# A change to a kernel

A Trainium2 kernel in raw Bass. Each change is traced through the code before it is run; then its result is given, and at the end why.

## The inputs

From the reference program:

~~~python
D_MODEL = 1024
BATCH = 1
SEQ = 256
DEPTH = 2
GRID_W = 64
CTX_LEN = 256
NA_HEADS = 8
NA_HEAD_DIM = 64
NA_WIDTH = NA_HEADS * NA_HEAD_DIM
NA_KR_MAX = 8
NA_KC = 16
SC_WIDTH = D_MODEL - NA_WIDTH
SC_CONV_W = 3
IN_WIDTH = 3 * NA_WIDTH + 3 * SC_WIDTH
CONF_CONV_W = 31
N_EXPERTS = 16
N_GROUPS = 4
EXPERTS_PER_GROUP = N_EXPERTS // N_GROUPS
TOP_K = 2
EXPERT_FF = 512
N_EVEN = (DEPTH + 1) // 2
N_ODD = DEPTH // 2
EPS = 1e-6
kernel_name = "hybrid_natten_shortconv_conformer_grouped_moe_dit"
SPLITS = [NA_WIDTH, 2 * NA_WIDTH, 3 * NA_WIDTH, 3 * NA_WIDTH + SC_WIDTH, 3 * NA_WIDTH + 2 * SC_WIDTH]
_drawn_inputs = setup_inputs
def setup_inputs(seed: int = 0) -> dict:
    key = jax.random.key(seed)
    ks = iter(jax.random.split(key, 32))
    nrm = lambda shape, s: jax.random.normal(next(ks), shape, jnp.float32) * s
    d = D_MODEL
    return {
        "x": nrm((BATCH, SEQ, d), 1.0),
        "c": nrm((BATCH, d), 1.0),
        "ctx": nrm((BATCH, CTX_LEN, d), 1.0),
        "c_ctx": nrm((d,), 1.0),
        "norm1_g": 1.0 + nrm((DEPTH, d), 0.02),
        "norm2_g": 1.0 + nrm((DEPTH, d), 0.02),
        "w_mod": nrm((DEPTH, d, 6 * d), 0.5 * d ** -0.5),
        "b_mod": nrm((DEPTH, 6 * d), 0.02),
        "na_w_in": nrm((N_EVEN, d, IN_WIDTH), d ** -0.5),
        "na_rpb": nrm((N_EVEN, NA_HEADS, 2 * NA_KR_MAX - 1, 2 * NA_KC - 1), 0.02),
        "sc_conv_w": nrm((N_EVEN, SC_CONV_W, SC_WIDTH), SC_CONV_W ** -0.5),
        "ab_w_out": nrm((N_EVEN, d, d), d ** -0.5),
        "cf_pw1_w": nrm((N_ODD, d, 2 * d), d ** -0.5),
        "cf_pw1_b": nrm((N_ODD, 2 * d), 0.02),
        "cf_dw_w": nrm((N_ODD, CONF_CONV_W, d), CONF_CONV_W ** -0.5),
        "cf_dw_b": nrm((N_ODD, d), 0.02),
        "cf_ln_g": 1.0 + nrm((N_ODD, d), 0.02),
        "cf_ln_b": nrm((N_ODD, d), 0.02),
        "cf_pw2_w": nrm((N_ODD, d, d), d ** -0.5),
        "cf_pw2_b": nrm((N_ODD, d), 0.02),
        "router_w": nrm((d, N_EXPERTS), d ** -0.5),
        "router_b": nrm((N_EXPERTS,), 0.01),
        "moe_w1": nrm((DEPTH, N_EXPERTS, d, EXPERT_FF), d ** -0.5),
        "moe_w3": nrm((DEPTH, N_EXPERTS, d, EXPERT_FF), d ** -0.5),
        "moe_w2": nrm((DEPTH, N_EXPERTS, EXPERT_FF, d), EXPERT_FF ** -0.5),
        "final_g": 1.0 + nrm((d,), 0.02),
    }
def setup_inputs(seed=0):
    import zlib
    import numpy as np
    out = dict(_drawn_inputs(seed))
    spreads = {}
    factors = {'na_rpb': 64.0,
     'cf_pw1_b': 5.407,
     'cf_ln_g': 16.992,
     'cf_ln_b': 7.218,
     'cf_pw2_b': 13.894,
     'final_g': 8.093}
    for name, (base, spread) in spreads.items():
        noise = np.random.default_rng([zlib.crc32(name.encode()), seed]).standard_normal(out[name].shape)
        drawn = base * np.exp(spread * noise) if base else spread * noise
        out[name] = __import__('jax').numpy.asarray(drawn.astype(out[name].dtype))
    for name, factor in factors.items():
        out[name] = (out[name] * factor).astype(out[name].dtype)
    return out
~~~

## The kernel

This version passes the check below. Parts that the changes do not touch are left out, as marked.

~~~python
from contextlib import ExitStack
import concourse.bass as bass
from concourse import mybir
F32 = mybir.dt.float32
F32R = mybir.dt.float32r
I32 = mybir.dt.int32
ALU = mybir.AluOpType
ACT = mybir.ActivationFunctionType
AX = mybir.AxisListType
P = 128
D = 1024
KC = D // P
SEQ = 256
CTX = 256
NT = SEQ // P
# ... lines 16 to 26 left out
GROUPS = 4
PER_GROUP = EXPERTS // GROUPS
# ... lines 29 to 31 left out
LOOPS = (GROUPS, GROUPS - 1)
PICKS = GROUPS - 1 + PER_GROUP
# ... lines 34 to 40 left out
W_GROUP = PER_GROUP * W_EXPERT
MODS = 12
QUAD = 32
QW = D // 4
C_ID, C_TRI, C_ROW = 0, P, 2 * P
C_SLOT = C_ROW + TILES * P
C_MASK = C_SLOT + TILES
C_PRIO = C_MASK + GRID_W
# ... lines 49 to 55 stand in the diff
SHIFTS = 4
STEPS = (TAPS + SHIFTS - 1) // SHIFTS
REP = SEQ + SHIFTS * (STEPS - 1)
UPAD = SEQ + 32
BA, BB, BC, BY, BT, BX = (0, 2), (1, 3), 3, 4, 6, 7
def expert_order():
    out = []
    for e in range(PER_GROUP):
        out += [(e, "w1"), (e, "w3")]
        if e:
            out.append((e - 1, "w2"))
    return out + [(PER_GROUP - 1, "w2")]
def first_stream():
# ... lines 69 to 74 left out
    def among(name_cols, mods_, per):
# ... lines 76 to 81 left out
        for i, u in enumerate(units):
# ... lines 83 to 85 left out
            out.append(u)
# ... lines 87 to 121 left out
PER = {
# ... lines 123 to 125 left out
    "gathered": (lambda L: 1, lambda L: 4 * L),
# ... lines 127 to 139 left out
SPILL_SEMS = ("gathered", "xg_rounded", "xg_rest", "w_rounded", "w_used", "unit_done", "silu_set", "hid_set", "hid_T", "hidT_rounded", "hidT_rest",
              "y_scaled", "y_rounded", "y_rest", "scattered", "x_added")
HEAD = 2
AFTER_LOOP = {"y_scaled": 10, "y_rounded": 10, "y_rest": 10, "scattered": 36, "x_added": 36, "gathered": 8, "xg_rounded": 16,
              "xg_rest": 16, "picked": 0, "spread_T": 0, "spread_set": 0}
ONE_WIDE = {"y_scaled": 5, "y_rounded": 5, "y_rest": 5, "scattered": 4, "x_added": 4, "gathered": 3, "xg_rounded": 6,
            "xg_rest": 6, "picked": NT * PER_GROUP, "spread_T": 3, "spread_set": 3}
class Turn:
    def __init__(self, L, g, sems, spill=None, spill_raw=None, after=None):
        self.L, self.g, self.sems, self.spill, self.spill_raw, self.after = L, g, sems, spill, spill_raw, after or {}
    def wait(self, eng, name, k):
        if name in self.after:
            eng.wait_ge(self.sems[name], self.after[name] + k)
            return
        per, base = (f(self.L) for f in PER[name])
        if self.spill is None:
            eng.wait_ge(self.sems[name], self.g * per + (base + k))
        elif k <= 0:
            eng.wait_ge(self.sems[name], GROUPS * per + base + k)
        else:
            eng.wait_ge(self.spill[name], k)
    def sem(self, name):
        return (self.sems if self.spill is None else self.spill)[name]
    def loaded(self, eng, j):
        u = MOE_U[self.L] + j
        if self.spill is None:
            eng.wait_ge(self.sems["raw_in"][u % RAW], self.g * (16 * W_GROUP // RAW) + 16 * (u // RAW + 1))
        else:
            eng.wait_ge(self.spill_raw[u % RAW], 16 * (j // RAW + 1))
    def loaded_sem(self, j):
        u = MOE_U[self.L] + j
# ... lines 171 to 177 stand in the diff
        def sem(name):
            return stack.enter_context(nc.semaphore(name))
        raw = sb("raw", [P, RAW, UNIT])
        whi = sb("whi", [P, SPL, UNIT], F32R)
        wlo = sb("wlo", [P, SPL, UNIT], F32R)
        xres = sb("xres", [P, NT, D])
        mods_at = nc.sbuf_base
        mods = sb("mods", [P, 6 * D])
        keep_at = nc.sbuf_base
        g2keep = sb("g2keep", [P, D])
        mrow = sb("mrow", [P, 2, QW])
        bmr_at = nc.sbuf_base
        bmr = sb("bmr", [P, 6, QW])
        gnr = sb("gnr", [P, 3, QW])
        cst = sb("cst", [P, C_N])
        ones = sb("ones", [P, P])
        cols = sb("cols", [P, R_N])
        wq = sb("wq", [P, D // QUAD, STEPS])
        rw = sb("rw", [P, KC, EXPERTS])
# ... lines 197 to 202 stand in the diff
        sb("arena", [P, room // 4])
        def at(name, shape, kb, dt=F32, base=None):
            n = 4
            for s in shape[1:]:
                n *= s
            where = (arena if base is None else base) + int(kb * 1024)
            assert base is not None or int(kb * 1024) + n <= room, (name, kb, room)
            return nc.alloc_sbuf_tensor_at(name, shape, dt, offset=where)
# ... lines 211 to 237 left out
        htok = at("htok", [P, NT, D], 0)
# ... lines 239 to 247 left out
        pick = at("pick", [P, NT, PICKS * P], 8)
        spread_of = at("spread_of", [P, PER_GROUP, SEQ], 46, F32R)
        spread = at("spread", [P, SEQ], 51, F32R)
        posB = at("posB", [P, SEQ], 52)
        gspill = at("gspill", [P, PER_GROUP], 53.5)
        gturn = at("gturn", [P, GROUPS, PER_GROUP], 53.5625)
        gate_of = at("gate_of", [P, PER_GROUP], 53.75)
        diag = at("diag", [P, NT, P], 54)
        rt = at("rt", [P, 14, NT, EXPERTS], 55)
        junk = at("junk", [P, NT, D], 16)
        pairs = at("pairs", [P, 2, NT * GROUPS, PER_GROUP ** 2], 57.5)
# ... lines 259 to 264 stand in the diff
                at("yhi3", [P, D], 0, F32R, base=keep_at))
        y_lo = (ylo, at("ylo1", [P, D], 8, F32R, base=mods_at), at("ylo2", [P, D], 16, F32R, base=mods_at),
                at("ylo3", [P, D], 0, F32R, base=bmr_at))
        fThi = at("fThi", [P, KC, SEQ], 0, F32R)
        fTlo = at("fTlo", [P, KC, SEQ], 8, F32R)
        uT = at("uT", [P, KC, UPAD], 16)
        pbB = at("pbB", [P, D], 25)
        sg = at("sg", [P, 2, SEQ], 29)
# ... lines 273 to 275 left out
        dg = at("dg", [P, 2, SHIFTS, STEPS, QUAD], 34)
# ... lines 277 to 284 left out
        ps = stack.enter_context(nc.psum_tensor("ps", [P, 8, HALF], F32))
        ident = cst[:, C_ID:C_ID + P]
# ... lines 287 to 317 left out
        h_set = sem("h_set")
# ... lines 319 to 327 left out
        spread_set = sem("spread_set")
# ... lines 329 to 339 left out
        a_rounded = sem("a_rounded")
        a_rest = sem("a_rest")
        x_mixed = sem("x_mixed")
        vec = sem("vec")
        routed = sem("routed")
        pick_set = sem("pick_set")
        route_pe = sem("route_pe")
        route_act = sem("route_act")
# ... lines 348 to 353 stand in the diff
        hid_set = sem("hid_set")
        hid_T = sem("hid_T")
        hidT_rounded = sem("hidT_rounded")
        hidT_rest = sem("hidT_rest")
        y_scaled = sem("y_scaled")
        y_rounded = sem("y_rounded")
        y_rest = sem("y_rest")
        scattered = sem("scattered")
# ... lines 362 to 380 left out
        sems = {"w_rounded": w_rounded, "w_used": w_used, "unit_done": unit_done, "xg_rounded": xg_rounded,
# ... lines 382 to 384 left out
                "gathered": gathered, "picked": sem("picked"), "spread_T": sem("spread_T"),
                "spread_set": sem("wide_spread_set")}
# ... lines 387 to 405 left out
        def _(eng):
# ... lines 407 to 427 left out
            def load_turn(tn, first):
                for j in range(W_GROUP):
# ... lines 430 to 435 left out
                    table = {"w1": moe_w1, "w3": moe_w3, "w2": moe_w2}[name]
                    src = table[tn.L, bass.ds(first + e, 1)]
# ... lines 438 to 478 left out
            def replicate(ch):
# ... lines 480 to 482 left out
                for s in range(SHIFTS // 2):
                    for g in range(SHIFTS):
                        eng.dma_start(urep[s * QUAD:(s + 1) * QUAD, ch % 3, g, :],
                                      uT[g * QUAD:(g + 1) * QUAD, ch, s:s + REP]).then_inc(rep_in[ch % 3], 16)
# ... lines 487 to 498 left out
        def _(eng):
# ... lines 500 to 505 left out
            def quads(tile):
                return tile[0:P:QUAD]
# ... lines 508 to 511 left out
            def mod_move(v):
                eng.wait_ge(mod_row, v - 1)
                eng.dma_start(mod_scratch[v].rearrange("(q n) -> q n", q=4),
                              mrow[0:P:QUAD, v % 2, :]).then_inc(mod_out[v % 2], 16)
            def mod_fill(v, dst):
                eng.wait_ge(mod_out[v % 2], 16 * (v // 2))
                eng.dma_start(dst, mod_scratch[v].partition_broadcast(P)).then_inc(mod_in[v], 16)
# ... lines 519 to 522 left out
            nc.gpsimd.tensor_copy(dwsort[:].rearrange("j (g s c) -> j g s c", s=SHIFTS, c=QUAD),
                                  dwst[:].rearrange("j (s g c) -> j g s c", s=SHIFTS, c=QUAD)).then_inc(dw_sorted, 1)
            eng.wait_ge(rpb_in, 16 * HEADS)
            eng.wait_ge(tensor_unit, 2 * KC)
            eng.dma_start(bias_scratch, rpbt[:].unsqueeze(1).broadcast_to([HEADS * 7, GRID_W, P])).then_inc(rpb_out, 16)
            def load_bias(h):
                for t in range(NT):
                    for half in range(2):
                        src = bass.AP(tensor=bias_scratch.tensor, offset=(h * 7 + 3 - 2 * t - half) * GRID_W * P + GRID_W - 1,
# ... lines 532 to 538 left out
            for h in range(HEADS):
                eng.wait_ge(bias_in[h], 64)
                full = bias[:, h].rearrange("p t (r c) -> p (t r) c", r=ROWS)
                mask = cst[:, C_MASK:C_MASK + GRID_W].unsqueeze(1).broadcast_to([P, NT * ROWS, GRID_W])
                nc.gpsimd.tensor_tensor(full, full, mask, ALU.add).then_inc(bias_masked, 1)
            for v in range(2, 5):
                mod_move(v)
            eng.wait_ge(scores, 2 * HEADS)
            for v in range(2, 5):
                mod_fill(v, mods[:, v * D:(v + 1) * D])
            mod_move(5)
            eng.dma_start(quads(bmr[:]), b_mod[1].rearrange("(v q n) -> q v n", v=6, q=4)).then_inc(mod_bias_in, 16)
            mod_fill(5, g2keep[:])
# ... lines 552 to 561 stand in the diff
            mod_next(8)
            for ch in range(KC):
                eng.wait_ge(gate_set, ch + 1)
                if ch >= 3:
                    eng.wait_ge(diag_used, ch - 2)
                for s in range(SHIFTS // 2, SHIFTS):
                    for g in range(SHIFTS):
                        eng.dma_start(urep[s * QUAD:(s + 1) * QUAD, ch % 3, g, :],
                                      uT[g * QUAD:(g + 1) * QUAD, ch, s:s + REP]).then_inc(rep_soft[ch % 3], 16)
            mod_move(9)
            mod_next(9)
            mod_move(10)
            mod_next(10)
            mod_move(11)
# ... lines 576 to 581 stand in the diff
        def _(eng):
            A = nc.scalar
            def round_dense(u, n):
                eng.wait_ge(raw_in[u % RAW], 16 * (u // RAW + 1))
                if n >= SPL:
                    eng.wait_ge(w_used, n - SPL + 1)
                A.copy(whi[:, n % SPL, :], raw[:, u % RAW, :]).then_inc(w_rounded, 1)
            def round_turn(tn, j):
# ... lines 590 to 608 left out
            eng.dma_start(cst[:], consts).then_inc(consts_in, 16)
# ... lines 610 to 645 left out
            A.copy(wq[:].rearrange("p k t -> p (k t)"), ps[:, 5, 0:D // QUAD * STEPS]).then_inc(cols_set, 1)
# ... lines 647 to 697 left out
            def gate_copy(tn):
                tn.wait(eng, "spread_T", 1)
                A.copy(gate_of[:], ps[:, BX, GATES:GATES + PER_GROUP]).then_inc(tn.sem("spread_set"), 1)
            def spread_copy(tn, a):
                tn.wait(eng, "spread_T", 2 + a)
                A.copy(spread_of[:, 2 * a:2 * a + 2, :].rearrange("p e n -> p (e n)"), ps[:, BX, :]).then_inc(tn.sem("spread_set"), 1)
            def experts(L):
# ... lines 705 to 714 left out
                A.activation(rt[:, 0].rearrange("p t n -> p (t n)"), ps[:, BX, 0:NT * EXPERTS], ACT.Sigmoid).then_inc(route_act, 1)
# ... lines 716 to 732 left out
                def xg_round(g, ahead=0):
                    eng.wait_ge(gathered, g + (4 * L + 1 + ahead))
# ... lines 735 to 751 left out
                def wide_xg_round(tn, i, e):
                    tn.wait(eng, "gathered", e + i)
                    for a in range(2):
                        A.copy((xghi, xg2hi)[e % 2][:, 4 * a:4 * a + 4, :],
                               ps[:, WIDE_XG[e] + a, :].rearrange("p (k n) -> p k n", k=4)).then_inc(tn.sem("xg_rounded"), 1)
# ... lines 757 to 760 left out
                        return
                    for a in range(2):
                        cut = slice(a * HALF, (a + 1) * HALF)
                        tn.wait(eng, "y_scaled", e + 1 + a)
                        A.copy(y_hi[e][:, cut], yg[:, cut]).then_inc(tn.sem("y_rounded"), 1)
                def wide(i):
                    tn = wide_turn(i)
                    if i:
                        gate_copy(tn)
                        wide_xg_round(tn, i, 0)
                    for j in range(W_GROUP):
                        if j == 3 and i == 0:
                            gate_copy(tn)
                        for a in range(2):
                            if j == WIDE_SPREAD[a] + 7:
                                spread_copy(tn, a)
                        if j == 8 and i == 0:
                            y_round(Turn(L, GROUPS - 1, sems))
                        for e in range(PER_GROUP):
                            if j == W13[e] + 4 + 5:
                                silu_of(tn, e)
                            if j == HID_T[e] + 6:
                                hidT_round(tn, e)
                            if e and j == WIDE_GATHER[e] + 4 + e // 2 * 2:
# ... lines 785 to 797 left out
                with eng.Fori(0, LOOPS[L] - 1) as g:
                    turn(Turn(L, g, sems))
                turn(Turn(L, LOOPS[L] - 1, sems), ahead=0)
                if L == 0:
                    y_round_halves(Turn(L, GROUPS, sems))
                else:
                    xg_round(LOOPS[L])
# ... lines 805 to 807 left out
                with eng.If(over > 0):
                    if L == 0:
                        tn = spill_turn()
                        tn.wait(eng, "gathered", 1)
# ... lines 812 to 875 left out
        def _(eng):
# ... lines 877 to 913 left out
            def modulated(dst, t, shift):
                V.scalar_tensor_tensor(out=dst[:, t, :], in0=dst[:, t, :], scalar=stat[:, 0, t:t + 1], in1=shift,
                                       op0=ALU.mult, op1=ALU.add).then_inc(h_set, 1)
# ... lines 917 to 945 left out
            link(V.memset(wq[P - QUAD:P, :, STEPS - 1:STEPS], 0.0))
# ... lines 947 to 1005 left out
            for n in range(8):
# ... lines 1007 to 1013 left out
                if n == 6:
                    eng.wait_ge(mod_in[4], 16)
                    eng.wait_ge(x_mixed, 7)
                    gained(htok, 0, gain2)
            def wide_pick(i):
                for e in range(PER_GROUP):
                    for t in range(NT):
                        V.tensor_scalar(pick[:, t, (GROUPS - 1 + e) * P:(GROUPS + e) * P], cst[:, C_ROW + 1 + i * P:C_ROW + 1 + (i + 1) * P],
                                        wpos[:, t, e:e + 1], None, ALU.is_equal).then_inc(wide_turn(i).sem("picked"), 1)
            def experts(L):
                eng.wait_ge(x_mixed, 8 * (L + 1))
                gained(htok, 1, gain2)
# ... lines 1026 to 1028 left out
                for t in range(NT):
                    modulated(htok, t, mods[:, 3 * D:4 * D])
# ... lines 1031 to 1051 left out
                off = cst[:, C_OFF:C_OFF + PER_GROUP ** 2].unsqueeze(1).broadcast_to(wide)
                low = cst[:, C_LOW:C_LOW + PER_GROUP ** 2].unsqueeze(1).broadcast_to(wide)
                gsc = rt[:, RANK].rearrange("p t n -> p (t n)")[:, 0:NT * GROUPS].rearrange("p (t g) -> p t g", t=NT)
                prio = cst[:, C_PRIO:C_PRIO + GROUPS].unsqueeze(1).broadcast_to([P, NT, GROUPS])
# ... lines 1056 to 1077 left out
                number = cst[:, C_PRIO:C_PRIO + GROUPS]
# ... lines 1079 to 1099 left out
                for t in range(NT):
                    V.tensor_scalar(pick[:, t, 0:slots * P], cst[:, C_ROW:C_ROW + slots * P], rt[:, POS, t, 0:1], None, ALU.is_equal) \
                     .then_inc(pick_set, 1)
                for t in range(NT):
                    V.tensor_scalar(diag[:, t, :], ident, rt[:, POS, t, 0:1], None, ALU.mult).then_inc(pos_diag, 1)
# ... lines 1105 to 1144 left out
                def x_add(tn, i, bank=BX):
# ... lines 1146 to 1149 left out
                def set_spread(column):
                    return V.tensor_scalar(spread[:], posB[:], column, None, ALU.is_equal)
                def hid_mul(tn, e):
                    tn.wait(eng, "silu_set", e + 1)
                    tn.wait(eng, "w_used", W13[e] + 8)
                    if tn.after:
                        gate = gate_of[:, e:e + 1]
                    elif tn.spill is None:
                        at_ = tn.g * PER_GROUP + e
                        gates = gturn[:].rearrange("p t e -> p (t e)")
                        gate = gates[:, at_:at_ + 1] if isinstance(at_, int) else gates[:, bass.ds(at_, 1)]
# ... lines 1161 to 1168 left out
                def wide_select():
# ... lines 1170 to 1173 left out
                    link(V.tensor_scalar(RR0[:, 4:8], cst[:, C_PRIO:C_PRIO + GROUPS], RR1[:, 1:2], None, ALU.is_equal))
# ... lines 1175 to 1177 left out
                def wide_places():
# ... lines 1179 to 1181 left out
                    of = ps[:, BX, 0:3 * PER_GROUP]
                    link(V.scalar_tensor_tensor(out=wpos[:], in0=of[:, 0:2 * PER_GROUP].rearrange("p (t e) -> p t e", t=NT), scalar=1.0,
                                                in1=wsel[:, 0], op0=ALU.add, op1=ALU.mult))
                    wide_pick(0)
                    link(V.tensor_scalar(RR0[:, 0:4], of[:, 2 * PER_GROUP:3 * PER_GROUP], P + 0.5, None, ALU.is_gt))
                    link(V.tensor_reduce(RR0[:, 8:9], RR0[:, 0:4], AX.X, ALU.max))
                    V.tensor_copy(flag[:, 0:1], RR0[:, 8:9]).then_inc(flag_set, 1)
                def turn(tn, first=HEAD, ahead=HEAD, prepare=False):
                    looped = tn.spill is None
                    for j in range(first, W_GROUP):
                        if prepare and j == 10:
                            wide_select()
                        if prepare and j == WIDE_PREFIX + 8:
# ... lines 1195 to 1205 left out
                        if looped:
# ... lines 1207 to 1209 left out
                            if j == SCATTER[3] + 6:
                                at_ = tn.g + C_SLOT
                                column = cst[:, at_:at_ + 1] if isinstance(at_, int) else cst[:, bass.ds(at_, 1)]
                                set_spread(column).then_inc(vec, 1)
# ... lines 1214 to 1222 left out
                def wide_xg_rest(tn, i, e):
                    for a in range(2):
                        tn.wait(eng, "xg_rounded", 2 * (e - 1 + i) + a + 1)
                        V.tensor_tensor((xglo, xg2lo)[e % 2][:, 4 * a:4 * a + 4, :],
                                        ps[:, WIDE_XG[e] + a, :].rearrange("p (k n) -> p k n", k=4),
# ... lines 1228 to 1242 left out
                        return
                    for a in range(2):
                        cut = slice(a * HALF, (a + 1) * HALF)
                        tn.wait(eng, "y_rounded", e + 1 + a)
                        V.tensor_tensor(y_lo[e][:, cut], yg[:, cut], y_hi[e][:, cut], ALU.subtract).then_inc(tn.sem("y_rest"), 1)
                def wide(i):
                    tn = wide_turn(i)
                    last = Turn(L, GROUPS - 1, sems)
# ... lines 1251 to 1256 stand in the diff
                                xg_remainder(GROUPS - 1)
                            if j == 5:
                                y_scale(last)
                            if j == 9:
                                y_remainder(last)
                        for e in range(PER_GROUP):
                            if j == W13[e] + 8 + 5:
                                if e == 0:
                                    tn.wait(eng, "spread_set", 1)
# ... lines 1266 to 1279 left out
                    hidT_remainder(tn, PER_GROUP - 1)
                    for e in range(2, PER_GROUP):
                        wide_y_scale(tn, e)
                        wide_y_rest(tn, e)
                    for k in range(4):
                        x_add(tn, k, LAST_BANKS[k])
                begin = Turn(L, 0, sems)
                for j in range(HEAD):
# ... lines 1288 to 1293 stand in the diff
                link(V.tensor_reduce(gturn[:, 0:LOOPS[L], :], by_slot[:, 0:LOOPS[L], :].rearrange("p t (g e) -> p t e g", e=PER_GROUP), AX.X, ALU.add))
                if L == 0:
                    link(V.tensor_scalar(rt[:, RR, 0, 0:GROUPS], cnt[:, 2 * GROUPS:3 * GROUPS], P + 0.5, None, ALU.is_gt))
                    link(V.tensor_reduce(rt[:, RR, 1, 0:1], rt[:, RR, 0, 0:GROUPS], AX.X, ALU.add))
                    link(V.tensor_tensor(rt[:, RR, 0, 4:8], rt[:, RR, 0, 0:GROUPS], cst[:, C_PRIO:C_PRIO + GROUPS], ALU.mult))
                    link(V.tensor_reduce(rt[:, RR, 1, 1:2], rt[:, RR, 0, 4:8], AX.X, ALU.add))
                    link(V.tensor_scalar(rt[:, RR, 1, 2:3], rt[:, RR, 1, 0:1], float(GROUPS), None, ALU.mult))
                    link(V.tensor_tensor(rt[:, RR, 1, 1:2], rt[:, RR, 1, 2:3], rt[:, RR, 1, 1:2], ALU.subtract))
# ... lines 1302 to 1304 left out
                with eng.Fori(0, LOOPS[L] - 1) as g:
                    turn(Turn(L, g, sems))
                own[0] += LOOPS[L] - 1
                turn(Turn(L, LOOPS[L] - 1, sems), ahead=0, prepare=L == 1)
# ... lines 1309 to 1317 left out
                with eng.If(over > 0):
# ... lines 1319 to 1321 left out
                  else:
                    tn = spill_turn()
                    last.wait(eng, "x_added", 4)
                    set_spread(cst[:, C_SLOT + GROUPS:C_SLOT + GROUPS + 1]).then_inc(spread_set, 1)
# ... lines 1326 to 1363 left out
            def stack(ch):
                if ch >= 2:
                    eng.wait_ge(diag_used, ch - 1)
                full = [P, SHIFTS, STEPS, QUAD]
                one = cst[:, C_STACK:C_STACK + QUAD].unsqueeze(1).unsqueeze(1).broadcast_to(full)
# ... lines 1369 to 1402 left out
            for n in range(8):
# ... lines 1404 to 1408 left out
                if n == 6:
                    eng.wait_ge(mod_in[10], 16)
                    eng.wait_ge(x_mixed, 15)
                    gained(htok, 0, gain2)
# ... lines 1413 to 1421 left out
        def _(eng):
# ... lines 1423 to 1429 left out
            def mod_unit(bank):
                u, v, k = mod_units.pop(0)
                eng.wait_ge(raw_in[u % RAW], 16 * (u // RAW + 1))
                for q in range(4):
                    ins = T.matmul(ps[q * QUAD:(q + 1) * QUAD, bank, 0:QW], pair[:, k, :], raw[:, u % RAW, q * QW:(q + 1) * QW],
# ... lines 1435 to 1446 left out
            T.transpose(ps[:, 4, 0:R_EARLY], early[:], cst[0:R_EARLY, C_ID:C_ID + R_EARLY]).then_inc(rows_T, 1)
            eng.wait_ge(pair_set, 1)
            sources = [(hx, 0), (hx, 1), (hc, 0), (hc, 1)]
            for u in range(2 * KC):
                mod_unit(u // KC)
                n = u - KC
                if n >= 0:
# ... lines 1454 to 1460 left out
                    for k in range(4):
                        ins = T.transpose(ps[:, 4 + n % 4, k * P:(k + 1) * P], src[:, t, (4 * a + k) * P:(4 * a + k + 1) * P], ident)
                    ins.then_inc(h_T, 1)
            for b in range(2):
                eng.wait_ge(rows_copied, b + 1)
                for h in range(2):
                    ins = T.transpose(ps[:, 2, (2 * b + h) * P:(2 * b + h + 1) * P], early_rows[:, b, h * P:(h + 1) * P], ident)
# ... lines 1468 to 1471 left out
            T.transpose(ps[:, 4, 0:R_N - R_EARLY], stage[:], cst[0:R_N - R_EARLY, C_ID:C_ID + R_N - R_EARLY]).then_inc(rows_T, 1)
            for g in range(D // QUAD):
                ins = T.transpose(ps[:, 5, g * STEPS:(g + 1) * STEPS], dwsort[:, g * P:(g + 1) * P], cst[0:STEPS, C_ID:C_ID + STEPS])
# ... lines 1475 to 1570 left out
            for n in range(16 + 1):
                if n + 2 < 16:
                    score(n + 2)
                if n < 16:
# ... lines 1575 to 1577 left out
                    for q in range(4):
                        ins = T.transpose(ps[:, n % 2, q * P:(q + 1) * P], prob[:, n % 2, q * P:(q + 1) * P], ident)
# ... lines 1580 to 1593 left out
            def experts(L):
                mods_before(MOE_U[L])
                for t in range(NT):
                    eng.wait_ge(h_set, 4 * L + t + 1)
                    for a in range(2):
                        for k in range(4):
                            ins = T.transpose(ps[:, 2 * t + a, k * P:(k + 1) * P],
                                              htok[:, t, (4 * a + k) * P:(4 * a + k + 1) * P], ident)
# ... lines 1602 to 1604 left out
                for t in range(NT):
                    eng.wait_ge(hT_rounded, 8 * L + 2 * t + 2)
                    for k in range(KC):
                        ins = T.matmul(ps[:, BX, t * EXPERTS:(t + 1) * EXPERTS], hTr[:, k, t * P:(t + 1) * P], rw[:, k, :],
# ... lines 1609 to 1612 left out
                tri = cst[:, C_TRI:C_TRI + P]
# ... lines 1614 to 1618 left out
                def gather(tile, done=gathered):
                    for k in range(KC):
                        dst = ps[:, k // 4, (k % 4) * P:(k % 4 + 1) * P]
                        for t in range(NT):
                            sel = pick[:, t, bass.ds(tile * P, P)] if not isinstance(tile, int) else pick[:, t, tile * P:(tile + 1) * P]
                            ins = T.matmul(dst, htok[:, t, k * P:(k + 1) * P], sel, start=(t == 0), stop=(t == NT - 1))
                    ins.then_inc(done, 1)
                eng.wait_ge(pick_set, 2 * L + 2)
                gather(0)
                eng.wait_ge(pos_diag, 2 * (L + 1))
                for t in range(NT):
                    ins = T.matmul(ps[:, BT, t * P:(t + 1) * P], ones[:], diag[:, t, :], start=True, stop=True)
                ins.then_inc(route_pe, 1)
                eng.wait_ge(routed, 2 * L + 2)
                for tile in range(TILES if L == 0 else GROUPS - 1):
# ... lines 1634 to 1640 stand in the diff
                    chosen = lambda t: wsel[:, 0, t, :]
                    T.matmul(ps[:, BX, 0:4], tri, chosen(0), start=True, stop=True)
                    T.matmul(ps[:, BX, 4:8], tri, chosen(1), start=True, stop=False)
                    T.matmul(ps[:, BX, 4:8], ones[:], chosen(0), start=False, stop=True)
                    T.matmul(ps[:, BX, 8:12], ones[:], chosen(0), start=True, stop=False)
                    T.matmul(ps[:, BX, 8:12], ones[:], chosen(1), start=False, stop=True).then_inc(route_pe, 1)
                def wide_gates(i):
                    tn = wide_turn(i)
                    tn.wait(eng, "picked", NT * PER_GROUP)
                    if i == 0:
                        eng.wait_ge(flag_set, 3)
# ... lines 1652 to 1657 stand in the diff
                    for e in (2 * a, 2 * a + 1):
                        for t in range(NT):
                            ins = T.transpose(ps[:, BX, (e % 2) * SEQ + t * P:(e % 2) * SEQ + (t + 1) * P], of(t, e), ident)
                    ins.then_inc(tn.sem("spread_T"), 1)
                def scatter(tn, i, bank=None, halves=False):
                    t, half = i // 2, i % 2
                    if i == 0:
                        tn.wait(eng, "y_rest", 1)
# ... lines 1666 to 1669 left out
                    dst = ps[:, BX if bank is None else bank, :]
# ... lines 1671 to 1673 left out
                def transpose_hidden(tn, e):
                    tn.wait(eng, "hid_set", e + 1)
                    for k in range(FC):
                        ins = T.transpose(ps[:, BT, k * P:(k + 1) * P], hid[:, k * P:(k + 1) * P], ident)
                    ins.then_inc(tn.sem("hid_T"), 1)
                order_ = expert_order()
                def turn(tn, prepare=False, ahead=True):
                    looped = tn.spill is None
                    for j in range(W_GROUP):
# ... lines 1683 to 1687 left out
                        if prepare and j == WIDE_PREFIX:
                            tn.wait(eng, "x_added", 4)
                            wide_prefix()
                        if prepare and j == WIDE_PREFIX + 12:
                            wide_gates(0)
                        if looped:
                            for i in range(4):
                                if j == SCATTER[i]:
                                    scatter(tn, i)
                        for ee in range(PER_GROUP):
# ... lines 1698 to 1704 stand in the diff
                                tn.wait(eng, "hidT_rest", e + 1)
                            for half in range(2):
                                cut = slice(half * HALF, (half + 1) * HALF)
                                ins = three(ps[:, BY + half, :], hidThi[:, q, :], hidTlo[:, q, :],
                                            moe_slot(whi, n)[:, cut], moe_slot(wlo, n)[:, cut],
                                            e == 0 and q == 0, e == PER_GROUP - 1 and q == 3)
                        else:
                            bank = (BA if name == "w1" else BB)[e % 2]
                            for k in range(2):
                                cut = slice(k * FF, (k + 1) * FF)
                                ins = three(ps[:, bank, :], xghi[:, 2 * q + k, :], xglo[:, 2 * q + k, :],
# ... lines 1716 to 1722 stand in the diff
                            ins = T.matmul(dst, htok[:, t, k * P:(k + 1) * P], pick[:, t, (GROUPS - 1 + e) * P:(GROUPS + e) * P],
                                           start=(t == 0), stop=(t == NT - 1))
                    ins.then_inc(tn.sem("gathered"), 1)
                def wide_scatter(tn, e):
                    tn.wait(eng, "y_rest", e + 1)
                    for i in range(4):
                        t, half = i // 2, i % 2
                        if e == PER_GROUP - 1 and i == 1:
# ... lines 1731 to 1733 left out
                                 start=(e == 0), stop=False)
                        ins = T.matmul(dst, spread_of[:, e, t * P:(t + 1) * P], y_lo[e][:, half * HALF:(half + 1) * HALF],
                                       start=False, stop=(e == PER_GROUP - 1))
                        if e == PER_GROUP - 1:
                            ins.then_inc(tn.sem("scattered"), 1)
                def wide(i):
                    tn = wide_turn(i)
                    last = Turn(L, GROUPS - 1, sems)
# ... lines 1742 to 1748 stand in the diff
                        e, name = order_[j // 4]
                        q = j % 4
                        n = MOE_W[L] + j
                        if i == 0:
                            if j == SCATTER[0]:
                                tn.wait(eng, "spread_set", 1)
                            for k in range(4):
                                if j == SCATTER[k]:
                                    scatter(last, k)
                        if j == WIDE_SPREAD[0]:
                            if i == 0:
                                last.wait(eng, "x_added", 4)
                            tn.wait(eng, "spread_set", 1)
                            wide_spread(tn, 0)
                        if j == WIDE_SPREAD[1]:
                            tn.wait(eng, "spread_set", 2)
                            wide_spread(tn, 1)
                        for ee in range(PER_GROUP):
# ... lines 1767 to 1773 stand in the diff
                                wide_scatter(tn, ee)
                        tn.wait(eng, "unit_done", j + 1)
                        if name == "w2":
                            if q == 0:
                                tn.wait(eng, "hidT_rest", e + 1)
                                if e:
                                    tn.wait(eng, "y_scaled", min(e, 2))
                            for half in range(2):
# ... lines 1782 to 1796 left out
                with eng.Fori(0, LOOPS[L] - 1) as g:
                    turn(Turn(L, g, sems))
                if L == 1:
                    turn(Turn(L, LOOPS[L] - 1, sems), prepare=True)
                    wide(0)
                else:
                    turn(Turn(L, LOOPS[L] - 1, sems), ahead=False)
# ... lines 1804 to 1808 left out
                with eng.If(over > 0):
                  if L == 1:
                    wide(1)
                  else:
                    tn = spill_turn()
                    gather(GROUPS, tn.sem("gathered"))
                    tn.wait(eng, "xg_rest", 2)
                    turn(tn)
                    eng.wait_ge(spread_set, 1)
# ... lines 1818 to 1824 left out
            for t in range(NT):
                eng.wait_ge(h_set, 2 + t + 1)
                for a in range(2):
                    for k in range(4):
                        ins = T.transpose(ps[:, 2 * t + a, k * P:(k + 1) * P], fh[:, t, (4 * a + k) * P:(4 * a + k + 1) * P], ident)
# ... lines 1830 to 1834 left out
            def conv(ch):
# ... lines 1836 to 1838 left out
                for j in range(STEPS):
                    for g in range(SHIFTS):
                        ins = T.matmul(ps[g * QUAD:(g + 1) * QUAD, ch, 0:SEQ], dg[:, ch % 2, g, j, :],
# ... lines 1842 to 1901 left out
                    ins.then_inc(w_used if t == NT - 1 else proj, 1)
                    npj += 1
                done_n += DENSE
            experts(1)
W13 = [expert_order().index((e, "w1")) * 4 for e in range(PER_GROUP)]
HID_T = [12, 20, 32, 44]
SCATTER = [10, 13, 16, 19]
XG_AT = 2
# ... lines 1910 to 1915 stand in the diff
WIDE_BY = [BY, BY, BY, 0]
LAST_BANKS = [2, 3, BX, BT]
GAINS = (4, 7, 10)
SUM_AFTER = {13: 2, 21: 3}
def mod_bank(v):
    return 6 + v % 2 if v < 7 else BY + v % 2
PROJ = {"out": 28, "pw1": 36, "pw2": 36 + 16}
def tile_ends():
    out, tiles, units = [], 0, 0
    for per, blocks in ((2, 2), (4, 2), (2, 2), (2, 2), (2, 2), (2, 2), (2, 4), (2, 8), (2, 4)):
        for _ in range(blocks):
# ... lines 1927 to 1929 left out
            for i in range(per - 1):
                tiles += 1
                out.append(("proj", tiles))
            out.append(("w_used", units))
    return out
TILE_END = tile_ends()
_INS = ["x", "c", "ctx", "c_ctx", "norm1_g", "norm2_g", "w_mod", "b_mod", "na_w_in", "na_rpb", "sc_conv_w", "ab_w_out",
        "cf_pw1_w", "cf_pw1_b", "cf_dw_w", "cf_dw_b", "cf_ln_g", "cf_ln_b", "cf_pw2_w", "cf_pw2_b", "router_w",
        "router_b", "moe_w1", "moe_w3", "moe_w2", "final_g"]
def shape_constants():
    import numpy as np
    k = np.zeros((P, C_N), np.float32)
    k[:, C_ID:C_ID + P] = np.eye(P)
    k[:, C_TRI:C_TRI + P] = np.triu(np.ones((P, P)), 1)
    k[:, C_ROW:C_ROW + TILES * P] = np.arange(TILES * P)
    k[:, C_SLOT:C_SLOT + TILES] = np.arange(P)[:, None] + P * np.arange(TILES)
    q = np.arange(GRID_W)
    start = np.clip(q - KCOL // 2, 0, GRID_W - KCOL)
    inside = (q[None, :] >= start[:, None]) & (q[None, :] < start[:, None] + KCOL)
# ... lines 1949 to 1954 stand in the diff
    return k
def kernel(**inputs):
    import numpy as np
    import concourse.bacc as bacc
    from concourse.bass_utils import run_bass_kernel_spmd
    nc = bacc.Bacc("TRN2", target_bir_lowering=False, num_devices=1)
    arrays, args = {}, []
    for name in _INS:
        a = np.ascontiguousarray(inputs[name])
        arrays[f"in_{name}"] = a
        args.append(nc.dram_tensor(f"in_{name}", a.shape, mybir.dt.from_np(a.dtype), kind="ExternalInput").ap())
    arrays["in_consts"] = shape_constants()
# ... lines 1967 to 1972 stand in the diff
    return r.results[0]["out_0"]
~~~

## The check

Each version is built for the chip and then run in the instruction-level simulator with its race detector on. The run must end, and the outputs must be finite and agree with the reference within bounds. A version can fail by a data race, a semaphore race, a deadlock, NaN or inf, wrong values, a read of memory that it has not written, or a refusal by the build. The simulator fills memory that was never written with NaN and refuses most reads of bytes that still belong to an earlier tile.

## Change 1, to the kernel above

~~~diff
--- before.py
+++ after.py
@@ -49,7 +49,8 @@
 C_LOW = C_PRIO + GROUPS
 C_OFF = C_LOW + PER_GROUP ** 2
 C_STACK = C_OFF + PER_GROUP ** 2
-C_N = C_STACK + QUAD
+C_TOK = C_STACK + QUAD
+C_N = C_TOK + 2 * NT
 R_C, R_CC, R_G, R_B, R_CONV, R_PW1, R_DWB, R_LNG, R_LNB = 0, 8, 16, 24, 40, 52, 68, 76, 84
 R_N = 92
 R_EARLY = R_CONV
@@ -171,7 +172,7 @@
         return (self.sems["raw_in"] if self.spill is None else self.spill_raw)[u % RAW]
 def program(nc, x, c, ctx, c_ctx, norm1_g, norm2_g, w_mod, b_mod, na_w_in, na_rpb, sc_conv_w, ab_w_out,
             cf_pw1_w, cf_pw1_b, cf_dw_w, cf_dw_b, cf_ln_g, cf_ln_b, cf_pw2_w, cf_pw2_b, router_w, router_b,
-            moe_w1, moe_w3, moe_w2, final_g, consts, bias_scratch, mod_scratch, out):
+            moe_w1, moe_w3, moe_w2, final_g, consts, bias_scratch, mod_scratch, tok_scratch, out):
     with ExitStack() as stack:
         def sb(name, shape, dt=F32):
             return stack.enter_context(nc.sbuf_tensor(name, shape, dt))
@@ -197,6 +198,7 @@
         rb = sb("rb", [P, EXPERTS])
         stat = sb("stat", [P, 3, 4])
         flag = sb("flag", [P, 8], I32)
+        places = sb("places", [P, GROUPS], I32)
         pair = sb("pair", [P, KC, QUAD])
         room = nc.sbuf_usable_end - nc.sbuf_base - 64
         arena = nc.sbuf_base + 31 & ~31
@@ -259,6 +261,7 @@
         wsel = at("wsel", [P, 2, NT, PER_GROUP], 59.5)
         wpos = at("wpos", [P, NT, PER_GROUP], 59.625)
         hTr = at("hTr", [P, KC, SEQ], 60)
+        xrow = at("xrow", [P, D], 68)
         xg2hi = at("xg2hi", [P, KC, P], 60, F32R)
         xg2lo = at("xg2lo", [P, KC, P], 64, F32R)
         y_hi = (yhi, at("yhi1", [P, D], 4, F32R, base=mods_at), at("yhi2", [P, D], 12, F32R, base=mods_at),
@@ -348,6 +351,9 @@
         flag_set = sem("flag_set")
         y_clear = sem("y_clear")
         gathered = sem("gathered")
+        tok_out = [sem("tok_out0"), sem("tok_out1")]
+        places_set = sem("places_set")
+        rows_of = sem("rows_of")
         xg_rounded = sem("xg_rounded")
         xg_rest = sem("xg_rest")
         silu_set = sem("silu_set")
@@ -552,10 +558,23 @@
             mod_move(6)
             def mod_next(v):
                 mod_fill(v, mods[:, (v - 6) * D:(v - 5) * D])
+            def tokens_out(L):
+                eng.wait_ge(h_set, 4 * L + 2)
+                eng.dma_start(tok_scratch[L * SEQ:(L + 1) * SEQ].rearrange("(t p) d -> p t d", p=P), htok[:]).then_inc(tok_out[L], 16)
+                eng.wait_ge(tok_out[L], 16)
+            def fetch_rows(L, column):
+                eng.indirect_dma_start(xrow[:], None, tok_scratch, bass.IndirectOffsetOnAxis(ap=places[:, column:column + 1], axis=0)) \
+                   .then_inc(rows_of, 16)
             eng.wait_ge(h_set, 2)
             mod_move(7)
             mod_next(6)
             mod_next(7)
+            tokens_out(0)
+            eng.wait_ge(places_set, 1)
+            for tile in range(1, GROUPS):
+                if tile > 1:
+                    eng.wait_ge(gathered, tile)
+                fetch_rows(0, tile - 1)
             eng.wait_ge(h_T, 13)
             eng.dma_start(pbB[:], cf_pw2_b[0].partition_broadcast(P)).then_inc(pw2b_in, 16)
             mod_move(8)
@@ -576,6 +595,16 @@
             mod_next(11)
             eng.wait_ge(h_set, 4)
             eng.dma_start(mods[:, 0:D], final_g.partition_broadcast(P)).then_inc(final_in, 16)
+            tokens_out(1)
+            eng.wait_ge(places_set, 2)
+            for tile in range(1, GROUPS - 1):
+                eng.wait_ge(gathered, GROUPS + tile)
+                fetch_rows(1, tile - 1)
+            eng.wait_ge(places_set, 3)
+            for e in range(1, PER_GROUP):
+                eng.wait_ge(gathered, 2 * GROUPS - 1 if e == 1 else 2 * GROUPS + e - 1)
+                fetch_rows(1, e - 1)
+            eng.wait_ge(rows_of, 16 * 8)
             eng.wait_ge(final_in, 16)
             eng.wait_ge(mod_bias_in, 16 * 5)
         @block.scalar
@@ -1251,6 +1280,10 @@
                     if i:
                         wide_pick(i)
                         wide_xg_rest(tn, i, 0)
+                    else:
+                        tn.wait(eng, "spread_T", 1)
+                        V.tensor_copy(places[:, 0:PER_GROUP - 1], ps[:, BX, GATES + PER_GROUP + 1:GATES + 2 * PER_GROUP]) \
+                         .then_inc(places_set, 1)
                     for j in range(W_GROUP):
                         if i == 0:
                             if j == XG_AT:
@@ -1288,6 +1321,7 @@
                     rest_turn(begin, j)
                 xg_remainder(0)
                 eng.wait_ge(route_pe, 4 * L + 4)
+                V.tensor_copy(places[:, 0:LOOPS[L] - 1], ps[:, BX, PLACES:PLACES + LOOPS[L] - 1]).then_inc(places_set, 1)
                 by_slot = ps[:, BX, 0:slots * EXPERTS].rearrange("p (t n) -> p t n", t=slots)
                 if L == 0:
                     link(V.tensor_reduce(gspill[:], by_slot[:, GROUPS, :].rearrange("p (g e) -> p e g", e=PER_GROUP), AX.X, ALU.add))
@@ -1634,7 +1668,16 @@
                     dst = ps[:, BX, tile * EXPERTS:(tile + 1) * EXPERTS]
                     for t in range(NT):
                         ins = T.matmul(dst, pick[:, t, tile * P:(tile + 1) * P], rt[:, 10, t, :], start=(t == 0), stop=(t == NT - 1))
+                token_number = lambda t: cst[:, C_TOK + NT * L + t:C_TOK + NT * L + t + 1]
+                for tile in range(1, LOOPS[L]):
+                    for t in range(NT):
+                        ins = T.matmul(ps[:, BX, PLACES + tile - 1:PLACES + tile], pick[:, t, tile * P:(tile + 1) * P],
+                                       token_number(t), start=(t == 0), stop=(t == NT - 1))
                 ins.then_inc(route_pe, 1)
+                def rows_turned(b):
+                    for k in range(KC):
+                        ins = T.transpose(ps[:, b + k // 4, (k % 4) * P:(k % 4 + 1) * P], xrow[:, k * P:(k + 1) * P], ident)
+                    return ins
                 of = lambda t, e: pick[:, t, (GROUPS - 1 + e) * P:(GROUPS + e) * P]
                 def wide_prefix():
                     eng.wait_ge(sel_set, 1)
@@ -1652,6 +1695,11 @@
                     for e in range(PER_GROUP):
                         for t in range(NT):
                             ins = T.matmul(ps[:, BX, GATES + e:GATES + e + 1], of(t, e), wsel[:, 1, t, e:e + 1],
+                                           start=(t == 0), stop=(t == NT - 1))
+                    for e in range(1, PER_GROUP if i == 0 else 0):
+                        for t in range(NT):
+                            at_ = GATES + PER_GROUP + e
+                            ins = T.matmul(ps[:, BX, at_:at_ + 1], of(t, e), token_number(t),
                                            start=(t == 0), stop=(t == NT - 1))
                     ins.then_inc(tn.sem("spread_T"), 1)
                 def wide_spread(tn, a):
@@ -1698,7 +1746,11 @@
                             if j == HID_T[ee]:
                                 transpose_hidden(tn, ee)
                                 if looped and ee == PER_GROUP - 1 and ahead:
-                                    gather(tn.g + 1)
+                                    if prepare:
+                                        gather(tn.g + 1)
+                                    else:
+                                        eng.wait_ge(rows_of, tn.g * 16 + (48 * L + 16))
+                                        rows_turned(0).then_inc(gathered, 1)
                         tn.wait(eng, "unit_done", j + 1)
                         if name == "w2":
                             if q == 0:
@@ -1716,7 +1768,11 @@
                                             moe_slot(whi, n)[:, cut], moe_slot(wlo, n)[:, cut],
                                             q == 0 and k == 0, q == 3 and k == 1)
                         ins.then_inc(tn.sem("w_used"), 1)
-                def wide_gather(tn, e):
+                def wide_gather(tn, e, i):
+                    if i == 0:
+                        eng.wait_ge(rows_of, 16 * (5 + e))
+                        rows_turned(WIDE_XG[e]).then_inc(tn.sem("gathered"), 1)
+                        return
                     for k in range(KC):
                         dst = ps[:, WIDE_XG[e] + k // 4, (k % 4) * P:(k % 4 + 1) * P]
                         for t in range(NT):
@@ -1742,7 +1798,7 @@
                     if i:
                         wide_turn(0).wait(eng, "x_added", 4)
                         wide_gates(i)
-                        wide_gather(tn, 0)
+                        wide_gather(tn, 0, i)
                     else:
                         eng.wait_ge(xg_rest, 8 * L + 2 * GROUPS)
                     for j in range(W_GROUP):
@@ -1767,7 +1823,7 @@
                             if j == HID_T[ee]:
                                 transpose_hidden(tn, ee)
                             if ee and j == WIDE_GATHER[ee]:
-                                wide_gather(tn, ee)
+                                wide_gather(tn, ee, i)
                         if j == W_GROUP - 2:
                             tn.wait(eng, "spread_set", 3)
                             for ee in range(2):
@@ -1910,6 +1966,7 @@
 WIDE_PREFIX = 28
 WIDE_SPREAD = [28, 36]
 GATES = 16
+PLACES = 96
 WIDE_GATHER = [None, 4, 12, 20]
 WIDE_XG = [0, 2, 0, 2]
 WIDE_Y = [20, 32, 44, 48]
@@ -1949,6 +2006,7 @@
     k[:, C_MASK:C_MASK + GRID_W] = np.tile(np.where(inside, 0.0, -1e30), (2, 1))
     k[:, C_PRIO:C_PRIO + GROUPS] = GROUPS - np.arange(GROUPS)
     i, j = np.divmod(np.arange(PER_GROUP ** 2), PER_GROUP)
+    k[:, C_TOK:C_TOK + 2 * NT] = np.arange(P)[:, None] + P * np.arange(2 * NT)
     k[:, C_STACK:C_STACK + QUAD] = np.tile(np.eye(QUAD), (P // QUAD, 1))
     k[:, C_LOW:C_LOW + PER_GROUP ** 2] = j < i
     k[:, C_OFF:C_OFF + PER_GROUP ** 2] = np.where(i == j, -1e30, 0.0)
@@ -1967,6 +2025,7 @@
     args.append(nc.dram_tensor("in_consts", [P, C_N], F32, kind="ExternalInput").ap())
     args.append(nc.dram_tensor("bias_scratch", [HEADS * 7, GRID_W, P], F32, kind="Internal").ap())
     args.append(nc.dram_tensor("mod_scratch", [MODS, D], F32, kind="Internal").ap())
+    args.append(nc.dram_tensor("tok_scratch", [2 * SEQ, D], F32, kind="Internal").ap())
     args.append(nc.dram_tensor("out_0", [1, SEQ, D], F32, kind="ExternalOutput").ap())
     program(nc, *args)
     r = run_bass_kernel_spmd(nc, [arrays], core_ids=[0])
~~~

### Trace

1. The hunks, in order.
 - Constants: `C_TOK`, with `C_N` up by 4 columns.
 - Signature gains `tok_scratch`.
 - SBUF: `places` [P,4] I32, 16 bytes.
 - Arena: `xrow` [P,D] at 68 KB, 4 KB.
 - Semaphores: `tok_out` (two), `places_set`, `rows_of`.
 - gpsimd: `tokens_out(0)` and three row fetches after `mod_next(7)`; `tokens_out(1)`, two fetches and three wide fetches at the end; a closing wait for 128.
 - Vector: copies PSUM bank BX to `places` in `wide(0)` (columns 21:24) and after `route_pe` (columns 96 on).
 - Tensor: token-number matmuls into BX, `rows_turned`, extra columns in `wide_gates`, turns and `wide_gather` fed from `xrow`.
 - `PLACES`, the constant fill, and the DRAM tensor with 512 rows.

2. Constants and arguments. `k[:, C_TOK:C_TOK + 2 * NT]` is p + 128*c for c = 0..3. `C_TOK + NT*L + t` gives L*256 + 128*t + p. The scratch write uses `tok_scratch[L * SEQ:(L + 1) * SEQ]` with `(t p) d -> p t d`, so token p of tile t lies in row L*256 + 128*t + p. They agree, and the largest is 511 of 512 rows. `cst` is loaded whole, so the new columns are written. The argument order in `kernel` matches the signature.

3. Token-number matmul. The stationary operand is the F32 `pick` slice [token, slot], the moving one an F32 [P,1] column. The output has slots on partitions, one column. L=0 has tiles 1..3 in columns 96..98; `by_slot` ends at slots*16, 80 for five slots. L=1 has tiles 1, 2 in columns 96, 97. Does `start` in a shared bank spoil earlier columns? Each group finishes its two matmuls before the next starts, and by the Trainium skill's page on PSUM the first-matmul flag clears bits, not data. Nothing is lost. An empty slot sums to 0.0, a legal row index; for L=1 it names layer 0's token 0, a finite row already written. Its gate is a sum over the same empty pick column, hence 0, and no token's spread matches that slot. A nonzero row there does no harm.

4. Copy to `places`. F32 to I32 on Vector is the kind of copy already used for `flag`. It follows `route_pe` 4L+4, whose increment now comes from the last new matmul; the count is unchanged. The `by_slot` reads follow on the same engine. BX is next written by PE at `SCATTER[0]`, which waits on Vector's `y_rest`; part of that wait's base is left out, but the new read stands ahead of the old `by_slot` reads and so finishes under the same guard.

5. gpsimd, L=0. `tokens_out(0)` waits h_set 2 (both token tiles), stores, and waits `tok_out[0]` 16. The scratch has landed before any fetch. Fetch tile 1 needs places_set 1. PE in turn g=0 waits rows_of 0*16+16 = 16, turns the rows, gathered becomes 2. Fetch tile 2 waits gathered 2; rows_of 32; turn g=1 waits 32, gathered 3. Fetch tile 3 waits 3; turn g=2 waits 48, gathered 4. Turn 3 has `ahead=False`. `gather(0)` supplied gathered 1. One DMA is in flight on `rows_of` at a time, so no increments mix, and `xrow` is refilled only after its transposes finished.

6. L=1. `gather(0)` gives 5. Fetch tile 1 waits 5; PE turn g=0 waits 48+16 = 64, gathered 6. Fetch tile 2 waits 6; turn g=1 waits 80, gathered 7. The turn with `prepare` at g=2 still runs `gather(3)` from pick slot 3, which is wide e=0, gathered 8 = `AFTER_LOOP["gathered"]`. `xg_round` values therefore keep their meaning.

7. Wide fetches. e=1 waits gathered 7 and gives rows_of 96; PE waits 16*(5+1) = 96, gathered 9. e=2 waits 2*4+1 = 9, rows_of 112, PE waits 112, gathered 10. e=3 waits 10, rows_of 128. The final wait is 16*8 = 128, matching 3+2+3 DMAs. `wide_gates` writes columns 16+4+e = 21..23; the copy takes 21:24 into places 0..2, and `fetch_rows(1, e - 1)` uses columns 0..2. For i=1 no token columns are made, and `wide_gather` takes the old path.

8. Overwriting `places`. The wide copy overwrites columns that fetches 4 and 5 read. It waits spread_T 1, which PE raises at j=40 of the last turn, after waiting rows_of 80. The L=1 copy follows PE's wait for 48 in the same way. Both are ordered.

9. Is the wide BX read safe from PE? After `wide_gates(0)`, the next printed BX write is `scatter(last, 0)` at j=10 of `wide(0)`, waiting on `y_rest` from `y_remainder(last)`, which Vector issues at j == 9, after the new copy. It is. ACT's `gate_copy` reads columns 16:20 of BX behind the same spread_T 1, with no order against Vector's read. The PSUM page of the Trainium skill counts two engines' reads of one bank at one time as a collision. As a memory race, two reads do not conflict; ACT's copy stands at j == 3 and Vector's before j = 0, so an overlap in time is possible, not certain. This stays open.

10. Does gpsimd block something needed? After the L=0 fetches comes `eng.wait_ge(h_T, 13)`. The initial transposes give 8, the first experts presumably 4, so 13 needs the conformer; gpsimd stood there throughout the first experts already. Before the fetches stand `mod_move(7)` and `mod_next(7)`. Were mod 7's units computed after the first experts, PE would wait for rows_of while gpsimd waits for mod 7. The stream order is left out. `mods_before(MOE_U[L])` runs before the turns, and the kernel holds mod 8 until after h_T 13 while taking 7 earlier, which fits 7 being ready first; but it is not proved. At L=1 all mods are issued before `tokens_out(1)`, and `final_in` is waited on after the fetches.

11. `htok` and `xrow` memory. PE's rows_of waits come after gpsimd's wait for tok_out, so `htok` is not overwritten under the store. `xrow` 68..72 KB lies past `hTr` and `xg2lo`, both ending at 68. Other arena names and the room are partly left out, so the space total cannot be formed.

12. `rows_turned`. `xrow` is [slot, D]; each transpose yields [D chunk, slot] in banks b and b+1, the same layout and columns as the matmul gather, F32 throughout. `indirect_dma_start(out, None, in, offset)` from gpsimd is the supported form.

13. Forecast. Counts, indices and layouts all close. The riskiest access is the refill of the single `xrow`, closed by `eng.wait_ge(gathered, ...)` before each `fetch_rows` after the first. Residual doubts are the unseen place of mod 7 in the stream, the arena room, and the ACT/Vector read of BX. A pass is the likeliest result.

Verdict before the run: it passes the check (chance of passing: 76 in 100).

### Result

The version failed with a data race.

~~~text
PsumBankConflict: PSUM bank conflict (core 0): Activation READ(ps) and the earlier DVE READ(ps) both use PSUM bank 7, partitions 0-31, and nothing orders them: the earlier instruction is DVE instruction #867 and engine Activation is only synchronized with DVE instructions through #866.
Prior Instruction I-5995 : DVE TensorCopy wait:S[spread_T]>=1 out=[dt.int32@places_set:[[4, 128], [1, 3]]] in=[dt.float32@ps_set+3605:[[4096, 128], [1, 3]]]  update:S[places_set]++1
Current Instruction I-3765 : ACT TensorCopy wait:S[spread_T]>=1 out=[dt.float32@gate_of_93_set:[[4, 128], [1, 4]]] in=[dt.float32@ps_set+3600:[[4096, 128], [1, 4]]]  update:S[wide_spread_set]++1
~~~

## Trying a fix

Step 9 left this open. The DVE copy into `places` (#867, ps+3605, bank 7) and ACT's `gate_copy` (ps+3600) both wait only for `spread_T` 1. ACT must also wait for that copy's increment, `places_set` 3; PE's later write already waits for both.

~~~diff
--- before.py
+++ after.py
@@ -800,4 +800,5 @@
                     for j in range(W_GROUP):
                         if j == 3 and i == 0:
+                            eng.wait_ge(places_set, 3)
                             gate_copy(tn)
                         for a in range(2):
~~~

Vector raises `places_set` at 1, 2 and 3, the third time when its `wide(0)` copy completes, so ACT's read of bank 7 follows it. That copy stands before Vector's j loop and needs only PE's `spread_T` and the finished turn, so a deadlock is unlikely. The wide fetches at rows_of 96 to 128 may not have been reached yet and could hide a second fault, but their counts close. Chance of passing: 86 in 100.

The patched version passed the check.

The run confirms that the ordered pair clears the check; the patched version was not run on a chip. This cures the fault: Vector's read now completes before ScalarE's starts. "ACT must also wait" is too strong: the opposite order would also part the reads. The run reported no second such place.

## Why change 1 failed

The deciding rule is that two engines' accesses to one PSUM bank and quadrant need an order, even for two reads of disjoint columns; the Trainium skill's PSUM page counts reads against reads. Before the change, Vector's reads in `wide_places` came before `flag_set` 3, for which PE waits in `wide_gates(0)`, so the `spread_T` 1 that releases `gate_copy` followed them; the new copy waits for that same `spread_T` 1.

On a chip the PSUM page has such overlapping reads raise `PSUM_COLLISION` and mostly return wrong data, so harm follows whenever the two overlap; that was not run.

The trace in hindsight. Step 9 went wrong. It found the exact pair and the PSUM page's rule, then wrote "As a memory race, two reads do not conflict" and left it as "possible, not certain". The check asks whether anything orders the accesses, and the step had already stated that nothing does. The positions j == 3 and before j = 0 lie on different queues and order nothing.

Step 13 then ranked the `xrow` refill as the riskiest access and forecast a pass, with the open pair listed only as a residual doubt. The counts in steps 5 to 7 hold: 3 + 2 + 3 fetches give 128, and the patched version runs to the end with them. The doubts about mod 7's place and the arena room were not the fault.

To carry over. When a change adds a PSUM access, look for an order, by one wait or a chain of them, between it and every other engine's access to that bank and 32-partition quadrant, reads included. A shared semaphore that releases both is no order between them.
